# A change to a kernel

A Trainium2 kernel in Tile for eight cores. Each change is traced through the code before it is run; then its result is given, and at the end why.

## The inputs

From the reference program:

~~~python
D_MODEL = 1024
BATCH = 1
SEQ = 512
DEPTH = 1
N_ATTN_HEADS = 8
ATTN_HEAD_DIM = 64
ATTN_WIDTH = N_ATTN_HEADS * ATTN_HEAD_DIM
Q_BLOCK = 128
FORGET_BIAS_OFFSET = 3.0
N_SGU_GROUPS = 8
SGU_GROUP_DIM = 64
SGU_WIDTH = N_SGU_GROUPS * SGU_GROUP_DIM
CHUNK = 128
N_BRANCHES = 2
D_FF = 2816
RMS_EPS = 1e-6
LN_EPS = 1e-5
IN_SIZES = (ATTN_WIDTH, ATTN_WIDTH, ATTN_WIDTH, N_ATTN_HEADS, SGU_WIDTH, SGU_WIDTH, N_BRANCHES * D_MODEL)
IN_WIDTH = sum(IN_SIZES)
SPLIT_POINTS = tuple(sum(IN_SIZES[:i + 1]) for i in range(len(IN_SIZES) - 1))
kernel_name = "macaron_fox_sgu_gated_hybrid"
_drawn_inputs = setup_float32
def setup_float32(seed: int = 0) -> dict:
    key = jax.random.key(0)
    ks = jax.random.split(key, 20)
    f32 = jnp.float32
    def nrm(k, shape, scale):
        return jax.random.normal(k, shape, f32) * scale
    L = DEPTH
    return {
        "x": nrm(ks[0], (BATCH, SEQ, D_MODEL), 1.0),
        "ffn1_norm": 1.0 + nrm(ks[1], (L, D_MODEL), 0.05),
        "ffn1_w_in": nrm(ks[2], (L, D_MODEL, 2 * D_FF), D_MODEL ** -0.5),
        "ffn1_w_out": nrm(ks[3], (L, D_FF, D_MODEL), D_FF ** -0.5),
        "mix_norm": 1.0 + nrm(ks[4], (L, D_MODEL), 0.05),
        "w_in": nrm(ks[5], (L, D_MODEL, IN_WIDTH), D_MODEL ** -0.5),
        "b_forget": FORGET_BIAS_OFFSET + nrm(ks[6], (L, N_ATTN_HEADS), 0.1),
        "b_gate": nrm(ks[7], (L, N_BRANCHES * D_MODEL), 0.1),
        "sgu_ln_gain": 1.0 + nrm(ks[8], (L, SGU_WIDTH), 0.05),
        "sgu_ln_bias": nrm(ks[9], (L, SGU_WIDTH), 0.05),
        "sgu_w_spatial": nrm(ks[10], (L, N_SGU_GROUPS, CHUNK, CHUNK), CHUNK ** -0.5),
        "sgu_b_spatial": 1.0 + nrm(ks[11], (L, N_SGU_GROUPS, CHUNK), 0.1),
        "w_up_attn": nrm(ks[12], (L, ATTN_WIDTH, D_MODEL), ATTN_WIDTH ** -0.5),
        "w_up_sgu": nrm(ks[13], (L, SGU_WIDTH, D_MODEL), SGU_WIDTH ** -0.5),
        "w_out": nrm(ks[14], (L, D_MODEL, D_MODEL), D_MODEL ** -0.5),
        "ffn2_norm": 1.0 + nrm(ks[15], (L, D_MODEL), 0.05),
        "ffn2_w_in": nrm(ks[16], (L, D_MODEL, 2 * D_FF), D_MODEL ** -0.5),
        "ffn2_w_out": nrm(ks[17], (L, D_FF, D_MODEL), D_FF ** -0.5),
        "final_norm": 1.0 + nrm(ks[18], (D_MODEL,), 0.05),
    }
def setup_float32(seed=0):
    import zlib
    import numpy as np
    out = dict(_drawn_inputs(seed))
    spreads = {}
    factors = {'b_forget': 53.872,
     'b_gate': 3.461,
     'sgu_ln_gain': 5.337,
     'sgu_ln_bias': 5.196,
     'ffn2_norm': 3.132}
    for name, (base, spread) in spreads.items():
        noise = np.random.default_rng([zlib.crc32(name.encode()), seed]).standard_normal(out[name].shape)
        drawn = base * np.exp(spread * noise) if base else spread * noise
        out[name] = __import__('jax').numpy.asarray(drawn.astype(out[name].dtype))
    for name, factor in factors.items():
        out[name] = (out[name] * factor).astype(out[name].dtype)
    return out
def setup_inputs():
    return {k: jnp.asarray(v).astype(jnp.bfloat16) for k, v in setup_float32(0).items()}
~~~

## The kernel

This version passes the check below.

~~~python
from concourse import mybir
import concourse.bass as bass
from concourse.masks import make_identity
AX = ("core_a", "core_b", "hbm")
F32 = mybir.dt.float32
BF = mybir.dt.bfloat16
ACT = mybir.ActivationFunctionType
OP = mybir.AluOpType
AXX = mybir.AxisListType.X
G = [list(range(8))]
WJ = [128, 128, 96]
HID = 352
def input_shard_spec():
    return {
        "ffn1_w_out": (None, AX, None),
        "ffn2_w_out": (None, AX, None),
        "sgu_w_spatial": (None, AX, None, None),
        "sgu_b_spatial": (None, AX, None),
        "sgu_ln_gain": (None, AX),
        "sgu_ln_bias": (None, AX),
        "b_forget": (None, AX),
    }
def kernel(tc, ins, outs):
    nc = tc.nc
    out = outs[0][0]
    V, S, P, T, SP = nc.vector, nc.scalar, nc.gpsimd, nc.tensor, nc.sync
    pid = nc.sync.partition_id()
    ET = mybir.EngineType
    from contextlib import ExitStack
    with ExitStack() as es:
        cst = es.enter_context(tc.sbuf_pool(name="cst", bufs=1))
        wk = es.enter_context(tc.sbuf_pool(name="wk", bufs=2))
        ps = es.enter_context(tc.psum_pool(name="ps", bufs=8))
        es.enter_context(tc.manual_schedule(engines={ET.PE, ET.Activation, ET.DVE, ET.SP, ET.Pool}))
        def bank(dtype=F32, n=512):
            return ps.tile([128, n], dtype, name="bank", tag="bank")
        def dep(inst, name):
            tc.add_manual_dep(inst.ins, name, mybir.DependencyInfo(
                mybir.DependencyClass.Sync, mybir.DependencyReason.DATA), reason="load order")
        x = ins["x"][0]
        X0 = cst.tile([128, 8192], BF, name="X0", tag="X0")
        xr = []
        w1 = cst.tile([128, 8, 2, HID], BF, name="w1", tag="wi")
        def win_view(w):
            return w.rearrange("(k p) (two n) -> p k two n", p=128, two=2)
        w1v, w2v = win_view(ins["ffn1_w_in"][0]), win_view(ins["ffn2_w_in"][0])
        for t in range(4):
            xt = X0[:, t * 1024:(t + 1) * 1024]
            (S if t < 2 else SP).dma_start(out=xt, in_=x[t * 128:(t + 1) * 128, :])
            xr.append(xt)
            for k in ((), (0, 1), (2,), (3, 4, 5, 6, 7))[t]:
                SP.dma_start(out=w1[:, k], in_=w1v[:, k, :, bass.ds(pid * HID, HID)])
        warm = cst.tile([128, 512], BF, name="warm")
        V.memset(warm[:], 0.0)
        vec1 = cst.tile([8, 128], BF, name="vec1")
        S.dma_start(out=vec1[:], in_=ins["ffn1_norm"][0].rearrange("(k p) -> k p", p=128))
        def load_wout(nm, w):
            tt = cst.tile([128, 3, 1024], BF, name=nm, tag="wo")
            i_ = SP.dma_start(out=tt[:, 0:2, :], in_=w[0:256, :].rearrange("(j p) n -> p j n", p=128))
            SP.dma_start(out=tt[0:96, 2, :], in_=w[256:352, :])
            return tt, i_
        w1o, _ = load_wout("w1o", ins["ffn1_w_out"][0])
        xo = cst.tile([128, 4, 128], BF, name="xo")
        SP.dma_start(out=xo[:], in_=x.rearrange("(t p) n -> p t n", p=128)[:, :, bass.ds(pid * 128, 128)])
        own4 = cst.tile([4, 128], BF, name="own4")
        SP.dma_start(out=own4[0:2, :], in_=ins["b_gate"][0].rearrange("(two n) -> two n", two=2)[:, bass.ds(pid * 128, 128)])
        SP.dma_start(out=own4[2:3, :], in_=ins["mix_norm"][:, bass.ds(pid * 128, 128)])
        SP.dma_start(out=own4[3:4, :], in_=ins["ffn2_norm"][:, bass.ds(pid * 128, 128)])
        wsp = cst.tile([128, 128], BF, name="wsp")
        SP.dma_start(out=wsp[:], in_=ins["sgu_w_spatial"][0, 0])
        rows1 = cst.tile([1, 320], BF, name="rows1")
        SP.dma_start(out=rows1[:, 0:128], in_=ins["sgu_b_spatial"][0])
        SP.dma_start(out=rows1[:, 128:192], in_=ins["sgu_ln_gain"][0].unsqueeze(0))
        SP.dma_start(out=rows1[:, 192:256], in_=ins["sgu_ln_bias"][0].unsqueeze(0))
        SP.dma_start(out=rows1[:, 256:257], in_=ins["b_forget"][0].unsqueeze(0))
        win = ins["w_in"][0].rearrange("(k p) n -> p k n", p=128)
        wvf = cst.tile([128, 8, 130], BF, name="wvf")
        wqk = cst.tile([128, 8, 128], BF, name="wqk")
        wu = cst.tile([128, 8, 64], BF, name="wu")
        wga = cst.tile([128, 8, 128], BF, name="wga")
        wgs = cst.tile([128, 8, 128], BF, name="wgs")
        wup = cst.tile([128, 8, 128], BF, name="wup")
        wout = cst.tile([128, 8, 128], BF, name="wout")
        g4b = cst.tile([128, 128], BF, name="g4b")
        SP.dma_start(out=wvf[:, :, 0:64], in_=win[:, :, bass.ds(pid * 64 + 1024, 64)])
        SP.dma_start(out=wvf[:, :, 64:128], in_=win[:, :, bass.ds(pid * 64 + 2056, 64)])
        SP.dma_start(out=wvf[:, :, 128:129], in_=win[:, :, bass.ds(pid + 1536, 1)])
        SP.dma_start(out=wqk[:, :, 0:64], in_=win[:, :, bass.ds(pid * 64, 64)])
        SP.dma_start(out=wqk[:, :, 64:128], in_=win[:, :, bass.ds(pid * 64 + 512, 64)])
        SP.dma_start(out=wu[:], in_=win[:, :, bass.ds(pid * 64 + 1544, 64)])
        SP.dma_start(out=wga[:], in_=win[:, :, bass.ds(pid * 128 + 2568, 128)])
        SP.dma_start(out=wgs[:], in_=win[:, :, bass.ds(pid * 128 + 3592, 128)])
        late = []
        def late_load(f):
            late.append(f)
        def up_load(hh):
            v_ = ins[("w_up_attn", "w_up_sgu")[hh]][0].rearrange("(r p) n -> p r n", p=64)
            return SP.dma_start(out=wup[hh * 64:hh * 64 + 64], in_=v_[:, :, bass.ds(pid * 128, 128)])
        w2ov = ins["ffn2_w_out"][0]
        late_load(lambda: [up_load(0), up_load(1)])
        late_load(lambda: [SP.dma_start(out=wout[:], in_=ins["w_out"][0].rearrange("(r p) n -> p r n", p=128)[
            :, :, bass.ds(pid * 128, 128)])])
        for k in range(0, 8, 2):
            late_load(lambda k=k: [SP.dma_start(out=w2[:, k_], in_=w2v[:, k_, :, bass.ds(pid * HID, HID)])
                                   for k_ in (k, k + 1)])
        late_load(lambda: [SP.dma_start(out=w2o[:, 0:2, :], in_=w2ov[0:256, :].rearrange("(j p) n -> p j n", p=128))])
        late_load(lambda: [SP.dma_start(out=w2o[0:96, 2, :], in_=w2ov[256:352, :]),
                           SP.dma_start(out=g4b[:], in_=ins["final_norm"][bass.ds(pid * 128, 128)].partition_broadcast(128))])
        def load_after(name, n=1):
            for i in range(n):
                if late:
                    for inst in late.pop(0)():
                        dep(inst, name)
        ident = cst.tile([128, 128], BF, name="ident")
        make_identity(nc, ident[:])
        identf = cst.tile([128, 128], F32, name="identf")
        P.tensor_copy(identf[:], ident[:])
        onesf = cst.tile([128, 128], F32, name="onesf")
        P.memset(onesf[:], 1.0)
        mhalf = cst.tile([128, 4], F32, name="mhalf")
        P.memset(mhalf[:], -0.5)
        halfI = cst.tile([128, 128], BF, name="halfI")
        quarI = cst.tile([128, 128], BF, name="quarI")
        onem = cst.tile([128, 1], BF, name="onem")
        negf = cst.tile([128, 128], F32, name="negf")
        one1 = cst.tile([1, 1], F32, name="one1")
        oneb = cst.tile([1, 128], BF, name="oneb")
        onec = cst.tile([128, 1], BF, name="onec")
        eps6 = cst.tile([128, 1], F32, name="eps6")
        tri = cst.tile([128, 128], F32, name="tri")
        cmask = cst.tile([128, 128], BF, name="cmask")
        wspm = cst.tile([128, 128], BF, name="wspm")
        P.memset(one1[:], 1.0)
        def constants():
            P.tensor_scalar(halfI[:], ident[:], 0.5, None, OP.mult)
            P.tensor_scalar(quarI[:], ident[:], 0.25, None, OP.mult)
            P.memset(onem[:], 1.0 / 1024)
            P.memset(negf[:], -1.0)
            P.memset(oneb[:], 1.0)
            P.memset(onec[:], 1.0)
            P.memset(eps6[:], 1e-6)
            P.memset(tri[:], 1.0)
            P.affine_select(out=tri[:], in_=tri[:], compare_op=OP.is_ge, fill=0.0, base=0,
                            pattern=[[1, 128]], channel_multiplier=-1)
            P.memset(cmask[:], 0.0)
            P.affine_select(out=cmask[:], in_=cmask[:], compare_op=OP.is_ge, fill=1e30, base=0,
                            pattern=[[-1, 128]], channel_multiplier=1)
            P.affine_select(out=wspm[:], in_=wsp[:], compare_op=OP.is_ge, fill=0.0, base=0,
                            pattern=[[-1, 128]], channel_multiplier=1)
        junk = cst.tile([1, 8], F32, name="junk")
        def table(func):
            S.activation(junk[:, 0:1], one1[:], func)
        def new(nm, shape, dt=F32):
            return cst.tile(shape, dt, name=nm)
        H2 = range(2)
        rcv1 = [new(f"rcv1{h}", [128, 8, 256], BF) for h in H2]
        hg1a = [new(f"hg1a{h}", [128, 8, 256], BF) for h in H2]
        st1a = [new(f"st1a{h}", [128, 8, 2]) for h in H2]
        lsa = [new(f"lsa{h}", [128, 8, 4]) for h in H2]
        ra = [new(f"ra{h}", [128, 8, 256], BF) for h in H2]
        mga = [new(f"mga{h}", [128, 8, 256], BF) for h in H2]
        hg2a = [new(f"hg2a{h}", [128, 8, 256], BF) for h in H2]
        st2a = [new(f"st2a{h}", [128, 8, 2]) for h in H2]
        rcv2 = [new(f"rcv2{t}", [128, 8, 128], BF) for t in range(4)]
        fin = [new(f"fin{t}", [128, 8, 65]) for t in range(4)]
        cc = es.enter_context(tc.collective(
            replica_groups=G, sems=26,
            shared_outs=[b[:] for b in rcv1 + hg1a + st1a + lsa + mga + hg2a + st2a + rcv2 + fin]
            + [ra[h][q * 64:q * 64 + 64] for h in H2 for q in range(2)]))
        sems = list(cc.sems)
        def send(dst, y, gather):
            i0 = len(nc.cur_bb.bb.instructions)
            sem = sems.pop(0)
            if gather:
                inc = cc.remote_dma_broadcast_einops(dst, y, remote_sem=sem, repeat="R p f -> S p R f")
            else:
                inc = cc.remote_dma_broadcast_einops(dst, y, remote_sem=sem, rearrange="R p S f -> S p R f")
            cc.wait_inc(sem, inc, acquire=[dst])
            return nc.cur_bb.bb.instructions[i0].name
        table(ACT.Silu)
        pw = bank()
        for _ in range(6):
            T.matmul(pw[:], lhsT=warm[:, 0:128], rhs=warm[:], start=True, stop=True)
        xg = X0[:, 4096:8192].rearrange("p (k r) -> p k r", k=8)
        ss = cst.tile([128, 4], F32, name="ss")
        pv_ = bank(BF, 1024)
        T.transpose(pv_[:, 0:8], vec1[:], ident[0:8, 0:8])
        g1 = cst.tile([128, 8], F32, name="g1")
        V.tensor_copy(g1[:], pv_[:, 0:8])
        def sq_act(t):
            jk = wk.tile([128, 1024], BF, name="jk", tag="tg")
            S.activation(jk[:], xr[t], ACT.Square, accum_out=ss[:, t:t + 1])
        def sq_dve(t):
            jk3 = wk.tile([128, 1024], BF, name="jk3", tag="sb")
            V.tensor_tensor_reduce(jk3[:], xr[t], xr[t], 1.0, 0.0, OP.mult, OP.add, ss[:, t:t + 1])
        def turn_x0(h, pts, t):
            for k in range(8):
                o = (k % 4) * 256 + t * 128
                T.transpose(pts[k // 4][:, o:o + 128], xr[2 * h + t][:, k * 128:(k + 1) * 128], ident[:])
        def turn_x1(h, pts):
            for k in range(8):
                src = pts[k // 4][:, (k % 4) * 256:(k % 4 + 1) * 256]
                dst = xg[:, k, h * 256:(h + 1) * 256]
                if k % 2 == 0:
                    V.tensor_scalar(dst, src, g1[:, k:k + 1], None, OP.mult)
                else:
                    S.activation(dst, src, ACT.Copy, scale=g1[:, k:k + 1])
        def rows_rstd(nm, h, mean):
            rq = new(f"rq{nm}{h}", [128, 2])
            if nm == "1":
                V.tensor_scalar(rq[:], mean, 1.0 / 1024, 1e-6, OP.mult, OP.add)
            else:
                V.tensor_scalar(rq[:], mean, 1e-6, None, OP.add)
            rr = new(f"rr{nm}{h}", [128, 2])
            P.tensor_tensor(rr[:], rq[:], mhalf[:, 0:2], OP.pow)
            return rr
        def spread(nm, h, rr):
            pb = bank()
            for t in range(2):
                dg = wk.tile([128, 128], F32, name="dg", bufs=4)
                V.tensor_scalar(dg[:], identf[:], rr[:, t:t + 1], None, OP.mult)
                T.matmul(pb[:, t * 128:(t + 1) * 128], lhsT=onesf[:], rhs=dg[:], start=True, stop=True)
            rs = new(f"rs{nm}{h}", [128, 256])
            S.copy(rs[:], pb[:, 0:256])
            return rs
        def evac(nm, h, j, pg, pu, rs, tanh):
            w = WJ[j]
            t1 = wk.tile([128, 256], F32, name="t1")
            V.tensor_tensor(t1[0:w], pg[0:w], rs[0:w], OP.mult)
            s1 = wk.tile([128, 256], BF, name="s1")
            if tanh:
                S.activation(s1[0:w], t1[0:w], ACT.Tanh, scale=0.5)
            else:
                S.activation(s1[0:w], t1[0:w], ACT.Silu)
            t2 = wk.tile([128, 256], BF, name="t2")
            V.tensor_tensor(t2[0:w], pu[0:w], rs[0:w], OP.mult)
            hd = new(f"{nm}h{h}{j}", [128, 256], BF)
            if tanh:
                t3 = wk.tile([128, 256], BF, name="t3")
                V.tensor_tensor(t3[0:w], t1[0:w], t2[0:w], OP.mult)
                V.scalar_tensor_tensor(hd[0:w], s1[0:w], 1.0, t3[0:w], OP.add, OP.mult)
            else:
                V.tensor_tensor(hd[0:w], s1[0:w], t2[0:w], OP.mult)
            return hd
        def in_j(w, j, rhs):
            p = bank()
            for g in range(2):
                for k in range(8):
                    T.matmul(p[0:WJ[j], g * 256:(g + 1) * 256], lhsT=w[:, k, g, j * 128:j * 128 + WJ[j]],
                             rhs=rhs(k), start=k == 0, stop=k == 7)
            return p[:, 0:256], p[:, 256:512]
        def out1(h, hid, dst, cts):
            for c in cts:
                po = bank()
                for kk in range(2):
                    k = 2 * c + kk
                    for j in range(3):
                        w = WJ[j]
                        T.matmul(po[:, kk * 256:(kk + 1) * 256], lhsT=w1o[0:w, j, k * 128:(k + 1) * 128],
                                 rhs=hid[j][0:w, :], start=j == 0, stop=j == 2)
                src = po[:].rearrange("p (s r) -> p s r", s=2)
                if c % 2 == 0:
                    V.tensor_copy(dst[:, 2 * c:2 * c + 2, :], src)
                else:
                    S.copy(dst[:, 2 * c:2 * c + 2, :], src)
        def stat_send(h, hT, dst, nm):
            sq = wk.tile([128, 256], BF, name="sq")
            S.activation(sq[:], hT, ACT.Square)
            pst = bank()
            for t in range(2):
                T.matmul(pst[:, t:t + 1], lhsT=sq[:, t * 128:(t + 1) * 128], rhs=onem[:], start=True, stop=True)
            st = new(f"st{nm}{h}", [128, 2])
            V.tensor_copy(st[:], pst[:, 0:2])
            return send(dst, st[:], True)
        def summed(nm, h, src):
            sm = new(f"sm{nm}{h}", [128, src.shape[2]])
            V.tensor_reduce(sm[:], src.rearrange("p r f -> p f r"), AXX, OP.add)
            return sm
        nbf = cst.tile([128, 1], F32, name="nbf")
        own = cst.tile([128, 4], F32, name="own")
        hbg = cst.tile([128, 4], F32, name="hbg")
        g2, g3 = own[:, 2:3], own[:, 3:4]
        hg3 = hbg[:, 3:4]
        lngb = cst.tile([128, 64], F32, name="lngb")
        wsT = cst.tile([128, 128], BF, name="wsT")
        wsum = cst.tile([1, 128], F32, name="wsum")
        lbf = cst.tile([1, 64], F32, name="lbf")
        Bc = cst.tile([128, 128], BF, name="Bc")
        xoT = cst.tile([128, 512], F32, name="xoT")
        xog = cst.tile([128, 512], F32, name="xog")
        def prep0():
            pb = bank()
            T.matmul(pb[:, 0:4], lhsT=own4[:], rhs=ident[0:4, 0:4], start=True, stop=True)
            T.matmul(pb[:, 4:5], lhsT=oneb[:], rhs=rows1[:, 256:257], start=True, stop=True)
            T.matmul(pb[:, 64:128], lhsT=oneb[:], rhs=rows1[:, 128:192], start=True, stop=True)
            V.tensor_copy(own[:], pb[:, 0:4])
            V.tensor_scalar(nbf[:], pb[:, 4:5], -1.0, None, OP.mult)
            V.tensor_scalar(hbg[:], own[:], 0.5, None, OP.mult)
            V.tensor_copy(lngb[:], pb[:, 64:128])
            pt = bank(BF, 1024)
            for t in range(4):
                T.transpose(pt[:, t * 128:(t + 1) * 128], xo[:, t, :], ident[:])
            T.transpose(pt[:, 512:640], wspm[:], ident[:])
            S.copy(xoT[:], pt[:, 0:512])
            V.tensor_scalar(xog[:], pt[:, 0:512], g2, None, OP.mult)
            V.tensor_copy(wsT[:], pt[:, 512:640])
            V.tensor_copy(lbf[:], rows1[:, 192:256])
        def prep1():
            pws = bank()
            T.matmul(pws[0:1, 0:128], lhsT=onec[:], rhs=wsT[:], start=True, stop=True)
            V.tensor_copy(wsum[:], pws[0:1, 0:128])
        def prep2():
            pB = bank()
            T.matmul(pB[64:128, 0:128], lhsT=lbf[:], rhs=wsum[:], start=True, stop=False)
            T.matmul(pB[64:128, 0:128], lhsT=oneb[:, 0:64], rhs=rows1[:, 0:128], start=False, stop=True)
            S.copy(Bc[64:128], pB[64:128, 0:128])
        pts0 = [bank(BF, 1024) for _ in range(2)]
        turn_x0(0, pts0, 0)
        turn_x0(0, pts0, 1)
        turn_x1(0, pts0)
        sq_act(0)
        sq_dve(1)
        rr1 = [rows_rstd("1", 0, ss[:, 0:2]), None]
        constants()
        rs1 = [None, None]
        accA = [(bank(), bank()) for _ in range(3)]
        for k in range(8):
            for j in range(3):
                for g in range(2):
                    T.matmul(accA[j][g][0:WJ[j], 0:256], lhsT=w1[:, k, g, j * 128:j * 128 + WJ[j]],
                             rhs=xg[:, k, 0:256], start=k == 0, stop=k == 7)
            if k == 2:
                pts1 = [bank(BF, 1024) for _ in range(2)]
                turn_x0(1, pts1, 0)
            if k == 3:
                turn_x0(1, pts1, 1)
                turn_x1(1, pts1)
                sq_act(2)
                sq_dve(3)
            if k == 5:
                rs1[0] = spread("1", 0, rr1[0])
                rr1[1] = rows_rstd("1", 1, ss[:, 2:4])
        hid1 = [[], []]
        for j in range(3):
            hid1[0].append(evac("f1", 0, j, accA[j][0][:, 0:256], accA[j][1][:, 0:256], rs1[0], False))
        xB = lambda k: xg[:, k, 256:512]
        pB0 = in_j(w1, 0, xB)
        rs1[1] = spread("1", 1, rr1[1])
        pB1 = in_j(w1, 1, xB)
        hid1[1].append(evac("f1", 1, 0, *pB0, rs1[1], False))
        y1 = [new(f"y1{h}", [128, 8, 256], BF) for h in H2]
        out1(0, hid1[0], y1[0], range(4))
        i_ = send(rcv1[0][:], y1[0][:], False)
        load_after(i_, 2)
        hid1[1].append(evac("f1", 1, 1, *pB1, rs1[1], False))
        pB2 = in_j(w1, 2, xB)
        hid1[1].append(evac("f1", 1, 2, *pB2, rs1[1], False))
        prep0()
        prep1()
        prep2()
        st = [dict(), dict()]
        def red1(h):
            pr = bank()
            for q in range(8):
                T.matmul(pr[:, 0:256], lhsT=halfI[:], rhs=rcv1[h][:, q, :], start=q == 0, stop=q == 7)
            hg = new(f"hg1{h}", [128, 256], BF)
            V.scalar_tensor_tensor(hg[:], pr[:, 0:256], g2, xog[:, h * 256:(h + 1) * 256], OP.mult, OP.add)
            i_ = send(hg1a[h][:], hg[:], True)
            load_after(i_)
            h1 = new(f"h1{h}", [128, 256])
            V.tensor_tensor(h1[:], pr[:, 0:256], xoT[:, h * 256:(h + 1) * 256], OP.add)
            st[h]["h1"] = h1
            stat_send(h, h1[:], st1a[h][:], "1")
        kT = new("kT", [64, 512], BF)
        cbs = new("cbs", [128, 512])
        vr = new("vr", [128, 4, 64], BF)
        sp = new("sp", [128, 4])
        def proj_rows(h):
            d = st[h]
            d["prow"] = p = bank()
            for t in range(2):
                for k in range(8):
                    T.matmul(p[:, t * 256:t * 256 + 129], lhsT=hg1a[h][:, k, t * 128:(t + 1) * 128], rhs=wvf[:, k, 0:129],
                             start=k == 0, stop=k == 7)
        def proj_cols(h):
            d = st[h]
            d["pqk"] = p = bank()
            for k in range(8):
                T.matmul(p[:, 0:256], lhsT=wqk[:, k, :], rhs=hg1a[h][:, k, :], start=k == 0, stop=k == 7)
            d["pu"] = p = bank()
            for k in range(8):
                T.matmul(p[64:128, 0:256], lhsT=wu[:, k, :], rhs=hg1a[h][:, k, :], start=k == 0, stop=k == 7)
        def proj_gates(h):
            d = st[h]
            d["pg"] = p = bank()
            for gi, w in enumerate((wga, wgs)):
                for k in range(8):
                    T.matmul(p[:, gi * 256:(gi + 1) * 256], lhsT=w[:, k, :], rhs=hg1a[h][:, k, :],
                             start=k == 0, stop=k == 7)
        def rstd2(h):
            d = st[h]
            d["rr"] = rows_rstd("2", h, summed("2", h, st1a[h][:])[:])
        def mix_in(h):
            d = st[h]
            rr, p = d["rr"], d["prow"].rearrange("p (t c) -> p t c", t=2)
            ft = new(f"ft{h}", [128, 2])
            V.scalar_tensor_tensor(ft[:], p[:, :, 128], -1.0, rr[:], OP.mult, OP.mult)
            S.activation(sp[:, 2 * h:2 * h + 2], ft[:], ACT.Softplus, bias=nbf[:])
            table(ACT.Gelu)
            d["rs"] = rs = spread("2", h, rr)
            gv = d["gv"] = new(f"gv{h}", [128, 2, 64])
            lst = new(f"lst{h}", [128, 4])
            for t in range(2):
                S.activation(gv[:, t, :], p[:, t, 64:128], ACT.Gelu, scale=rr[:, t:t + 1], accum_out=lst[:, t:t + 1])
            tu = wk.tile([128, 256], F32, name="tu")
            V.tensor_tensor(tu[64:128], d["pu"][64:128, 0:256], rs[64:128], OP.mult)
            d["gu"] = gu = new(f"gu{h}", [128, 256], BF)
            S.activation(gu[64:128], tu[64:128], ACT.Gelu)
            table(ACT.Exp)
            jv = wk.tile([128, 64], F32, name="jv")
            for t in range(2):
                V.tensor_tensor_reduce(jv[:], gv[:, t, :], gv[:, t, :], 1.0, 0.0, OP.mult, OP.add, lst[:, 2 + t:3 + t])
            send(lsa[h][:], lst[:], True)
            qT = d["qT"] = new(f"qT{h}", [64, 256], BF)
            V.scalar_tensor_tensor(qT[:], d["pqk"][0:64, 0:256], -0.125, rs[0:64], OP.mult, OP.mult)
            V.tensor_tensor(kT[:, h * 256:(h + 1) * 256], d["pqk"][64:128, 0:256], rs[64:128], OP.mult)
            V.tensor_tensor(vr[:, 2 * h:2 * h + 2, :], p[:, :, 0:64], rr[:].unsqueeze(2).to_broadcast([128, 2, 64]), OP.mult)
            gm = new(f"gm{h}", [128, 256])
            if h == 0:
                V.tensor_scalar(gm[:, 0:128], tri[:], sp[:, 0:1], None, OP.mult)
                V.tensor_scalar(gm[:, 128:256], tri[:], sp[:, 1:2], sp[:, 0:1], OP.mult, OP.add)
                pre = d["pre"] = new("pre", [128, 2])
                V.tensor_tensor(pre[:, 0:1], sp[:, 0:1], sp[:, 1:2], OP.add)
            else:
                pre = st[0]["pre"]
                V.tensor_tensor(pre[:, 1:2], pre[:, 0:1], sp[:, 2:3], OP.add)
                for t in range(2):
                    V.tensor_scalar(gm[:, t * 128:(t + 1) * 128], tri[:], sp[:, 2 + t:3 + t], pre[:, t:t + 1], OP.mult, OP.add)
            d["gm"] = gm
        def attend0(h):
            d = st[h]
            pcb = bank()
            for t in range(2):
                T.matmul(pcb[:, t * 128:(t + 1) * 128], lhsT=negf[:], rhs=d["gm"][:, t * 128:(t + 1) * 128],
                         start=True, stop=True)
            V.tensor_copy(cbs[:, h * 256:(h + 1) * 256], pcb[:, 0:256])
            d["pS"] = {}
            for tt in (1, 0):
                t = 2 * h + tt
                w = (t + 1) * 128
                pS = bank()
                T.matmul(pS[:, 0:w], lhsT=d["qT"][:, tt * 128:(tt + 1) * 128], rhs=kT[:, 0:w], start=True, stop=False)
                T.matmul(pS[:, t * 128:w], lhsT=ident[:], rhs=cmask[:], start=False, stop=True)
                d["pS"][tt] = pS
            d["e"] = {}
            for tt in (1, 0):
                w = (2 * h + tt + 1) * 128
                sb = wk.tile([128, 512], F32, name="sb")
                nm = wk.tile([128, 1], F32, name="nm", bufs=4)
                V.tensor_tensor_reduce(sb[:, 0:w], d["pS"][tt][:, 0:w], cbs[:, 0:w], 1.0, 3e38, OP.add, OP.min, nm[:])
                pe = wk.tile([128, 512], BF, name="pe")
                sm = wk.tile([128, 1], F32, name="sm", bufs=4)
                S.activation(pe[:, 0:w], sb[:, 0:w], ACT.Exp, bias=nm[:], scale=-1.0, accum_out=sm[:])
                d["e"][tt] = (pe, sm)
        def attend1(h):
            d = st[h]
            d["pt"] = {}
            for tt in (1, 0):
                t = 2 * h + tt
                w = (t + 1) * 128
                pe, sm = d["e"][tt]
                rm = wk.tile([128, 1], F32, name="rm", bufs=4)
                V.reciprocal(rm[:], sm[:])
                pn = wk.tile([128, 512], BF, name="pn")
                V.tensor_scalar(pn[:, 0:w], pe[:, 0:w], rm[:], None, OP.mult)
                pt = bank(BF, 1024)
                for k in range(t + 1):
                    T.transpose(pt[:, k * 128:(k + 1) * 128], pn[:, k * 128:(k + 1) * 128], ident[:])
                PT = wk.tile([128, 512], BF, name="PT")
                S.copy(PT[:, 0:w], pt[:, 0:w])
                d["pt"][tt] = PT
        def attend2(h):
            d = st[h]
            pA = bank()
            for tt in (1, 0):
                t = 2 * h + tt
                for k in range(t + 1):
                    T.matmul(pA[0:64, tt * 128:(tt + 1) * 128], lhsT=vr[:, k, :],
                             rhs=d["pt"][tt][:, k * 128:(k + 1) * 128], start=k == 0, stop=k == t)
            d["aT"] = aT = new(f"aT{h}", [128, 256], BF)
            V.tensor_copy(aT[0:64], pA[0:64, 0:256])
            i_ = send(ra[h][0:64], aT[0:64], True)
            load_after(i_)
        def sgu0(h):
            d = st[h]
            ls = summed("l", h, lsa[h][:])
            mu = new(f"mu{h}", [128, 2])
            V.tensor_scalar(mu[:], ls[:, 0:2], 1.0 / 512, None, OP.mult)
            mu2 = new(f"mu2{h}", [128, 2])
            V.tensor_tensor(mu2[:], mu[:], mu[:], OP.mult)
            var = new(f"var{h}", [128, 2])
            V.scalar_tensor_tensor(var[:], ls[:, 2:4], 1.0 / 512, mu2[:], OP.mult, OP.subtract)
            V.tensor_scalar(var[:], var[:], 1e-5, None, OP.add)
            rv = new(f"rv{h}", [128, 2])
            P.tensor_tensor(rv[:], var[:], mhalf[:, 0:2], OP.pow)
            zA = new(f"zA{h}", [128, 2, 64])
            for t in range(2):
                V.scalar_tensor_tensor(zA[:, t, :], d["gv"][:, t, :], mu[:, t:t + 1], lngb[:], OP.subtract, OP.mult)
            d["zb"] = zb = new(f"zb{h}", [128, 2, 64], BF)
            V.tensor_tensor(zb[:], zA[:], rv[:].unsqueeze(2).to_broadcast([128, 2, 64]), OP.mult)
        def sgu1(h):
            d = st[h]
            zb = d["zb"]
            pm = bank()
            T.matmul(pm[64:128, 0:256], lhsT=ident[64:128, 64:128],
                     rhs=Bc[64:128].unsqueeze(1).to_broadcast([64, 2, 128]), start=True, stop=False)
            for n in range(2):
                T.matmul(pm[64:128, n * 128:(n + 1) * 128], lhsT=zb[:, n, :], rhs=wsT[:], start=False, stop=n == 1)
            V.tensor_tensor(d["aT"][64:128], pm[64:128, 0:256], d["gu"][64:128], OP.mult)
            i_ = send(ra[h][64:128], d["aT"][64:128], True)
            load_after(i_)
        def gates(h):
            d = st[h]
            tg = wk.tile([128, 2, 256], F32, name="tg")
            V.tensor_tensor(tg[:], d["pg"][:].rearrange("p (g r) -> p g r", g=2),
                            d["rs"][:].unsqueeze(1).to_broadcast([128, 2, 256]), OP.mult)
            th = d["th"] = new(f"th{h}", [128, 2, 256])
            for gi in range(2):
                S.activation(th[:, gi, :], tg[:, gi, :], ACT.Tanh, bias=hbg[:, gi:gi + 1], scale=0.5)
        def up(h):
            d = st[h]
            pu = [bank(), bank()]
            for r in range(8):
                for q in range(2):
                    T.matmul(pu[q][:, 0:256], lhsT=wup[q * 64:q * 64 + 64, r, :], rhs=ra[h][q * 64:q * 64 + 64, r, :],
                             start=r == 0, stop=r == 7)
            m = []
            for q in range(2):
                mq = wk.tile([128, 256], F32, name=f"m{q}")
                V.scalar_tensor_tensor(mq[:], d["th"][:, q, :], 1.0, pu[q][:, 0:256], OP.add, OP.mult)
                m.append(mq)
            mg = new(f"mg{h}", [128, 256], BF)
            V.tensor_tensor(mg[:], m[0][:], m[1][:], OP.add)
            i_ = send(mga[h][:], mg[:], True)
            load_after(i_)
            h1g = d["h1g"] = new(f"h1g{h}", [128, 256])
            V.tensor_scalar(h1g[:], d["h1"][:], g3, None, OP.mult)
        def mix_out(h):
            d = st[h]
            ph = bank()
            for k in range(8):
                T.matmul(ph[:, 0:256], lhsT=wout[:, k, :], rhs=mga[h][:, k, :], start=k == 0, stop=k == 7)
            hg = new(f"hg2{h}", [128, 256], BF)
            V.scalar_tensor_tensor(hg[:], ph[:, 0:256], hg3, d["h1g"][:], OP.mult, OP.add)
            i_ = send(hg2a[h][:], hg[:], True)
            load_after(i_)
            h2 = d["h2"] = new(f"h2{h}", [128, 256])
            V.scalar_tensor_tensor(h2[:], ph[:, 0:256], 0.5, d["h1"][:], OP.mult, OP.add)
            stat_send(h, h2[:], st2a[h][:], "2")
        def rstd3(h):
            d = st[h]
            d["rr3"] = rows_rstd("3", h, summed("3", h, st2a[h][:])[:])
        def residual(h):
            d = st[h]
            pres = bank()
            for t in range(2):
                T.transpose(pres[:, t * 128:(t + 1) * 128], d["h2"][:, t * 128:(t + 1) * 128], identf[:])
            d["h2r"] = h2r = new(f"h2r{h}", [128, 2, 128])
            S.copy(h2r[:], pres[:, 0:256].rearrange("p (t n) -> p t n", t=2))
        def ffn2_in(h, j):
            d = st[h]
            d.setdefault("acc", {})[j] = in_j(w2, j, lambda k: hg2a[h][:, k, :])
        def ffn2_evac(h, j):
            d = st[h]
            if j == 0:
                d["rs3"] = spread("3", h, d["rr3"])
            d.setdefault("hid", []).append(evac("f2", h, j, *d["acc"][j], d["rs3"], True))
        X1 = cst.tile([128, 8192], BF, name="X1", tag="X0")
        y2 = [X1[:, t * 1024:(t + 1) * 1024] for t in range(4)]
        res = [X1[:, (t + 4) * 1024:(t + 5) * 1024].rearrange("p (s f) -> p s f", s=8) for t in range(4)]
        def ffn2_out(t):
            hid, tt = st[t // 2]["hid"], t % 2
            for h in range(2):
                p = bank()
                for j in range(3):
                    w = WJ[j]
                    T.matmul(p[:], lhsT=hid[j][0:w, tt * 128:(tt + 1) * 128], rhs=w2o[0:w, j, h * 512:(h + 1) * 512],
                             start=j == 0, stop=j == 2)
                if h == 0:
                    V.tensor_copy(y2[t][:, 0:512], p[:])
                else:
                    S.copy(y2[t][:, 512:1024], p[:])
            send(rcv2[t][:], y2[t][:].rearrange("p (s f) -> p s f", s=8), False)
        def post2(t):
            pr = bank()
            for q in range(8):
                T.matmul(pr[:, 0:128], lhsT=quarI[:], rhs=rcv2[t][:, q, :], start=q == 0, stop=q == 7)
            hb = new(f"hb{t}", [128, 65])
            h3 = wk.tile([128, 128], F32, name="h3")
            V.tensor_tensor(h3[:], pr[:, 0:128], st[t // 2]["h2r"][:, t % 2, :], OP.add)
            jk = wk.tile([128, 128], BF, name="jk2")
            S.activation(jk[:], h3[:], ACT.Square, accum_out=hb[:, 64:65])
            V.tensor_tensor(hb[:, 0:64].bitcast(BF), h3[:], g4b[:], OP.mult)
            send(fin[t][:], hb[:], True)
        def final(t):
            sm = wk.tile([128, 1], F32, name="fs")
            V.tensor_reduce(sm[:], fin[t][:, :, 64], AXX, OP.add)
            sq = wk.tile([128, 1], F32, name="fq")
            S.activation(sq[:], sm[:], ACT.Sqrt, bias=eps6[:], scale=1.0 / 1024)
            rc = wk.tile([128, 1], F32, name="fr")
            V.reciprocal(rc[:], sq[:])
            V.tensor_scalar(res[t][:], fin[t][:, :, 0:64].bitcast(BF), rc[:], None, OP.mult)
            SP.dma_start(out=out[t * 128:(t + 1) * 128, :], in_=X1[:, (t + 4) * 1024:(t + 5) * 1024])
        w2 = cst.tile([128, 8, 2, HID], BF, name="w2", tag="wi")
        red1(0)
        table(ACT.Softplus)
        out1(1, hid1[1], y1[1], range(4))
        w2o = cst.tile([128, 3, 1024], BF, name="w2o", tag="wo")
        i_ = send(rcv1[1][:], y1[1][:], False)
        load_after(i_)
        proj_rows(0)
        rstd2(0)
        proj_cols(0)
        mix_in(0)
        red1(1)
        attend0(0)
        proj_gates(0)
        attend1(0)
        attend2(0)
        sgu0(0)
        sgu1(0)
        gates(0)
        table(ACT.Softplus)
        rstd2(1)
        proj_rows(1)
        proj_cols(1)
        mix_in(1)
        up(0)
        attend0(1)
        proj_gates(1)
        attend1(1)
        mix_out(0)
        attend2(1)
        sgu0(1)
        sgu1(1)
        gates(1)
        rstd3(0)
        for j in range(3):
            ffn2_in(0, j)
            ffn2_evac(0, j)
            if j == 0:
                up(1)
            if j == 2:
                mix_out(1)
        residual(0)
        ffn2_out(0)
        ffn2_out(1)
        load_after(i_, 9)
        rstd3(1)
        for j in range(3):
            ffn2_in(1, j)
            ffn2_evac(1, j)
            if j == 0:
                post2(0)
            if j == 1:
                post2(1)
        table(ACT.Sqrt)
        residual(1)
        ffn2_out(2)
        ffn2_out(3)
        final(0)
        final(1)
        post2(2)
        post2(3)
        final(2)
        final(3)
~~~

## The check

Each version is built for the chip and then run in the instruction-level simulator with its race detector on. The run must end, and the outputs must be finite and agree with the reference within bounds. A version can fail by a data race, a semaphore race, a deadlock, NaN or inf, wrong values, a read of memory that it has not written, or a refusal by the build. The simulator fills memory that was never written with NaN and refuses most reads of bytes that still belong to an earlier tile. Tile gives a tile its slot at its first write; tiles of one tag take their slots in the order in which the code first writes them, while other ready work may be reordered; a deadlock over slots is found when the kernel is built.

## Change 1, to the kernel above

~~~diff
--- before.py
+++ after.py
@@ -214,12 +214,17 @@
             rr = new(f"rr{nm}{h}", [128, 2])
             P.tensor_tensor(rr[:], rq[:], mhalf[:, 0:2], OP.pow)
             return rr
-        def spread(nm, h, rr):
-            pb = bank()
+        def diag(rr):
+            dgs = []
             for t in range(2):
                 dg = wk.tile([128, 128], F32, name="dg", bufs=4)
                 V.tensor_scalar(dg[:], identf[:], rr[:, t:t + 1], None, OP.mult)
-                T.matmul(pb[:, t * 128:(t + 1) * 128], lhsT=onesf[:], rhs=dg[:], start=True, stop=True)
+                dgs.append(dg)
+            return dgs
+        def spread(nm, h, dgs):
+            pb = bank()
+            for t in range(2):
+                T.matmul(pb[:, t * 128:(t + 1) * 128], lhsT=onesf[:], rhs=dgs[t][:], start=True, stop=True)
             rs = new(f"rs{nm}{h}", [128, 256])
             S.copy(rs[:], pb[:, 0:256])
             return rs
@@ -263,9 +268,11 @@
                     V.tensor_copy(dst[:, 2 * c:2 * c + 2, :], src)
                 else:
                     S.copy(dst[:, 2 * c:2 * c + 2, :], src)
-        def stat_send(h, hT, dst, nm):
+        def squared(hT):
             sq = wk.tile([128, 256], BF, name="sq")
-            S.activation(sq[:], hT, ACT.Square)
+            S.activation(sq[:], hT[:], ACT.Square)
+            return sq
+        def stat_send(h, sq, dst, nm):
             pst = bank()
             for t in range(2):
                 T.matmul(pst[:, t:t + 1], lhsT=sq[:, t * 128:(t + 1) * 128], rhs=onem[:], start=True, stop=True)
@@ -332,21 +339,23 @@
             if k == 2:
                 pts1 = [bank(BF, 1024) for _ in range(2)]
                 turn_x0(1, pts1, 0)
-            if k == 3:
+                dg0 = diag(rr1[0])
+            if k == 4:
                 turn_x0(1, pts1, 1)
+                rs1[0] = spread("1", 0, dg0)
                 turn_x1(1, pts1)
-                sq_act(2)
-                sq_dve(3)
-            if k == 5:
-                rs1[0] = spread("1", 0, rr1[0])
-                rr1[1] = rows_rstd("1", 1, ss[:, 2:4])
         hid1 = [[], []]
         for j in range(3):
             hid1[0].append(evac("f1", 0, j, accA[j][0][:, 0:256], accA[j][1][:, 0:256], rs1[0], False))
+            if j == 0:
+                sq_act(2)
+                sq_dve(3)
+                rr1[1] = rows_rstd("1", 1, ss[:, 2:4])
+        dg1 = diag(rr1[1])
         xB = lambda k: xg[:, k, 256:512]
         pB0 = in_j(w1, 0, xB)
-        rs1[1] = spread("1", 1, rr1[1])
         pB1 = in_j(w1, 1, xB)
+        rs1[1] = spread("1", 1, dg1)
         hid1[1].append(evac("f1", 1, 0, *pB0, rs1[1], False))
         y1 = [new(f"y1{h}", [128, 8, 256], BF) for h in H2]
         out1(0, hid1[0], y1[0], range(4))
@@ -355,9 +364,6 @@
         hid1[1].append(evac("f1", 1, 1, *pB1, rs1[1], False))
         pB2 = in_j(w1, 2, xB)
         hid1[1].append(evac("f1", 1, 2, *pB2, rs1[1], False))
-        prep0()
-        prep1()
-        prep2()
         st = [dict(), dict()]
         def red1(h):
             pr = bank()
@@ -370,7 +376,9 @@
             h1 = new(f"h1{h}", [128, 256])
             V.tensor_tensor(h1[:], pr[:, 0:256], xoT[:, h * 256:(h + 1) * 256], OP.add)
             st[h]["h1"] = h1
-            stat_send(h, h1[:], st1a[h][:], "1")
+            st[h]["sq"] = squared(h1)
+        def red1b(h):
+            stat_send(h, st[h]["sq"], st1a[h][:], "1")
         kT = new("kT", [64, 512], BF)
         cbs = new("cbs", [128, 512])
         vr = new("vr", [128, 4, 64], BF)
@@ -403,28 +411,30 @@
         def mix_in(h):
             d = st[h]
             rr, p = d["rr"], d["prow"].rearrange("p (t c) -> p t c", t=2)
+            dgs = diag(rr)
+            gv = d["gv"] = new(f"gv{h}", [128, 2, 64])
+            lst = new(f"lst{h}", [128, 4])
+            for t in range(2):
+                S.activation(gv[:, t, :], p[:, t, 64:128], ACT.Gelu, scale=rr[:, t:t + 1], accum_out=lst[:, t:t + 1])
             ft = new(f"ft{h}", [128, 2])
             V.scalar_tensor_tensor(ft[:], p[:, :, 128], -1.0, rr[:], OP.mult, OP.mult)
-            S.activation(sp[:, 2 * h:2 * h + 2], ft[:], ACT.Softplus, bias=nbf[:])
-            table(ACT.Gelu)
-            d["rs"] = rs = spread("2", h, rr)
-            gv = d["gv"] = new(f"gv{h}", [128, 2, 64])
-            lst = new(f"lst{h}", [128, 4])
-            for t in range(2):
-                S.activation(gv[:, t, :], p[:, t, 64:128], ACT.Gelu, scale=rr[:, t:t + 1], accum_out=lst[:, t:t + 1])
+            d["rs"] = rs = spread("2", h, dgs)
+            jv = wk.tile([128, 64], F32, name="jv")
+            for t in range(2):
+                V.tensor_tensor_reduce(jv[:], gv[:, t, :], gv[:, t, :], 1.0, 0.0, OP.mult, OP.add, lst[:, 2 + t:3 + t])
+            send(lsa[h][:], lst[:], True)
             tu = wk.tile([128, 256], F32, name="tu")
             V.tensor_tensor(tu[64:128], d["pu"][64:128, 0:256], rs[64:128], OP.mult)
             d["gu"] = gu = new(f"gu{h}", [128, 256], BF)
             S.activation(gu[64:128], tu[64:128], ACT.Gelu)
+            S.activation(sp[:, 2 * h:2 * h + 2], ft[:], ACT.Softplus, bias=nbf[:])
             table(ACT.Exp)
-            jv = wk.tile([128, 64], F32, name="jv")
-            for t in range(2):
-                V.tensor_tensor_reduce(jv[:], gv[:, t, :], gv[:, t, :], 1.0, 0.0, OP.mult, OP.add, lst[:, 2 + t:3 + t])
-            send(lsa[h][:], lst[:], True)
             qT = d["qT"] = new(f"qT{h}", [64, 256], BF)
             V.scalar_tensor_tensor(qT[:], d["pqk"][0:64, 0:256], -0.125, rs[0:64], OP.mult, OP.mult)
             V.tensor_tensor(kT[:, h * 256:(h + 1) * 256], d["pqk"][64:128, 0:256], rs[64:128], OP.mult)
             V.tensor_tensor(vr[:, 2 * h:2 * h + 2, :], p[:, :, 0:64], rr[:].unsqueeze(2).to_broadcast([128, 2, 64]), OP.mult)
+        def forget(h):
+            d = st[h]
             gm = new(f"gm{h}", [128, 256])
             if h == 0:
                 V.tensor_scalar(gm[:, 0:128], tri[:], sp[:, 0:1], None, OP.mult)
@@ -436,14 +446,13 @@
                 V.tensor_tensor(pre[:, 1:2], pre[:, 0:1], sp[:, 2:3], OP.add)
                 for t in range(2):
                     V.tensor_scalar(gm[:, t * 128:(t + 1) * 128], tri[:], sp[:, 2 + t:3 + t], pre[:, t:t + 1], OP.mult, OP.add)
-            d["gm"] = gm
-        def attend0(h):
-            d = st[h]
             pcb = bank()
             for t in range(2):
-                T.matmul(pcb[:, t * 128:(t + 1) * 128], lhsT=negf[:], rhs=d["gm"][:, t * 128:(t + 1) * 128],
+                T.matmul(pcb[:, t * 128:(t + 1) * 128], lhsT=negf[:], rhs=gm[:, t * 128:(t + 1) * 128],
                          start=True, stop=True)
             V.tensor_copy(cbs[:, h * 256:(h + 1) * 256], pcb[:, 0:256])
+        def attend0(h):
+            d = st[h]
             d["pS"] = {}
             for tt in (1, 0):
                 t = 2 * h + tt
@@ -452,6 +461,8 @@
                 T.matmul(pS[:, 0:w], lhsT=d["qT"][:, tt * 128:(tt + 1) * 128], rhs=kT[:, 0:w], start=True, stop=False)
                 T.matmul(pS[:, t * 128:w], lhsT=ident[:], rhs=cmask[:], start=False, stop=True)
                 d["pS"][tt] = pS
+        def attend0b(h):
+            d = st[h]
             d["e"] = {}
             for tt in (1, 0):
                 w = (2 * h + tt + 1) * 128
@@ -556,7 +567,9 @@
             load_after(i_)
             h2 = d["h2"] = new(f"h2{h}", [128, 256])
             V.scalar_tensor_tensor(h2[:], ph[:, 0:256], 0.5, d["h1"][:], OP.mult, OP.add)
-            stat_send(h, h2[:], st2a[h][:], "2")
+            d["sq"] = squared(h2)
+        def mix_out_b(h):
+            stat_send(h, st[h]["sq"], st2a[h][:], "2")
         def rstd3(h):
             d = st[h]
             d["rr3"] = rows_rstd("3", h, summed("3", h, st2a[h][:])[:])
@@ -573,7 +586,7 @@
         def ffn2_evac(h, j):
             d = st[h]
             if j == 0:
-                d["rs3"] = spread("3", h, d["rr3"])
+                d["rs3"] = spread("3", h, diag(d["rr3"]))
             d.setdefault("hid", []).append(evac("f2", h, j, *d["acc"][j], d["rs3"], True))
         X1 = cst.tile([128, 8192], BF, name="X1", tag="X0")
         y2 = [X1[:, t * 1024:(t + 1) * 1024] for t in range(4)]
@@ -611,40 +624,57 @@
             V.reciprocal(rc[:], sq[:])
             V.tensor_scalar(res[t][:], fin[t][:, :, 0:64].bitcast(BF), rc[:], None, OP.mult)
             SP.dma_start(out=out[t * 128:(t + 1) * 128, :], in_=X1[:, (t + 4) * 1024:(t + 5) * 1024])
+        def warmth(n):
+            pw = bank()
+            for _ in range(n):
+                T.matmul(pw[:, 0:256], lhsT=warm[:, 0:128], rhs=warm[:, 0:256], start=True, stop=True)
+        prep0()
         w2 = cst.tile([128, 8, 2, HID], BF, name="w2", tag="wi")
+        warmth(6)
         red1(0)
-        table(ACT.Softplus)
-        out1(1, hid1[1], y1[1], range(4))
+        table(ACT.Gelu)
+        prep1()
+        out1(1, hid1[1], y1[1], (0, 1))
+        red1b(0)
+        prep2()
+        out1(1, hid1[1], y1[1], (2, 3))
         w2o = cst.tile([128, 3, 1024], BF, name="w2o", tag="wo")
         i_ = send(rcv1[1][:], y1[1][:], False)
         load_after(i_)
+        rstd2(0)
         proj_rows(0)
-        rstd2(0)
         proj_cols(0)
         mix_in(0)
         red1(1)
+        red1b(1)
         attend0(0)
+        forget(0)
+        attend0b(0)
         proj_gates(0)
         attend1(0)
         attend2(0)
         sgu0(0)
         sgu1(0)
         gates(0)
-        table(ACT.Softplus)
+        table(ACT.Gelu)
         rstd2(1)
         proj_rows(1)
         proj_cols(1)
         mix_in(1)
+        attend0(1)
         up(0)
-        attend0(1)
+        forget(1)
+        attend0b(1)
         proj_gates(1)
         attend1(1)
         mix_out(0)
         attend2(1)
+        mix_out_b(0)
         sgu0(1)
         sgu1(1)
         gates(1)
         rstd3(0)
+        load_after(i_, 9)
         for j in range(3):
             ffn2_in(0, j)
             ffn2_evac(0, j)
@@ -653,9 +683,9 @@
             if j == 2:
                 mix_out(1)
         residual(0)
+        mix_out_b(1)
         ffn2_out(0)
         ffn2_out(1)
-        load_after(i_, 9)
         rstd3(1)
         for j in range(3):
             ffn2_in(1, j)
~~~

### Trace

1. The diff, hunk by hunk.
   - `spread` splits: `diag(rr)` makes two `dg` tiles (pool `wk`, `bufs=4`) on VectorE; `spread(nm, h, dgs)` keeps the `bank()`, two matmuls and `S.copy`.
   - `stat_send` splits: `squared(hT)` writes `sq` (`wk`, two slots); `stat_send` takes `sq`.
   - The first FFN loop: `diag(rr1[0])` at `k == 2`; at `k == 4` come `turn_x0(1, pts1, 1)`, `spread`, `turn_x1(1, pts1)`. `sq_act(2)`, `sq_dve(3)` and `rows_rstd` move into the evac loop.
   - `spread("1", 1, dg1)` moves after `pB1`.
   - `prep0/1/2` move to the main sequence; `red1` splits off `red1b`.
   - `mix_in` is reordered; `forget` takes the `gm` and `pcb` work; `attend0` splits off `attend0b`.
   - `mix_out` splits off `mix_out_b`; `ffn2_evac` calls `diag` inline.
   - `warmth(6)` takes a bank; the main sequence is reordered; `load_after(i_, 9)` moves earlier.

2. `diag`. `dg` has four slots and at most two pairs exist before use. `dg0` is written at `k == 2` and read at `k == 4`; `dg1` is written after the evac loop and read after `pB1`. `rr1[0]` comes from `P.tensor_tensor(... OP.pow)`, issued before the loop. Both operands of `V.tensor_scalar` are SBUF tiles. Closed.

3. Banks in the first FFN loop. The pool is `ps` with `bufs=8`, one tag "bank", each tile one bank.
   - Before the loop: `pw` has no reader beyond its own matmuls; `pv_` is read by `V.tensor_copy(g1[:], pv_[:, 0:8])`; `pts0` is read by `turn_x1(0, pts0)`. All four can be released on instructions already issued.
   - At `k = 0`: six `accA` tiles receive first writes. Their readers are `evac("f1", 0, j, ...)`, after the loop. Six held.
   - At `k = 2`: `turn_x0(1, pts1, 0)` writes `pts1[0]` for k 0 to 3 and `pts1[1]` for k 4 to 7. Eight held.
   - At `k = 3`: nothing now. The old code read `pts1` here through `turn_x1`, before the next `bank()`.
   - At `k = 4`: `turn_x0(1, pts1, 1)` writes both tiles again. Then `rs1[0] = spread("1", 0, dg0)` takes `pb = bank()` and issues `T.matmul(pb[:, t * 128:(t + 1) * 128], lhsT=onesf[:], ...)`. That is a ninth tile.

4. Question: can any of the eight be free when `pb` is first written?
   - An `accA` tile is freed only after `evac`, whose first line multiplies by `rs[0:w]`, that is `rs1[0]`. This is produced by `S.copy(rs[:], pb[:, 0:256])`, which needs `pb`. Those tiles also await matmuls for k 4 to 7 (k 4's are issued just before this point, 5 to 7 after it on the PE). No `accA` slot can come.
   - A `pts1` tile is freed after `turn_x1(1, pts1)`. Its even k are on VectorE, its odd k on ScalarE: `pts1[0]` is read by `S.activation` for k 1 and 3, `pts1[1]` for k 5 and 7. Both tiles need ScalarE.

5. Question: can these ScalarE reads run before `S.copy(rs, pb)`? The code places `S.copy` inside `spread`, ahead of `turn_x1`. The kernel enters `tc.manual_schedule(engines={ET.PE, ET.Activation, ET.DVE, ET.SP, ET.Pool})`, which names ScalarE and TensorE, so their streams are read as following the written order. The Trainium skill's PSUM page states that ScalarE and VectorE queues are strict FIFO, so an activation queued behind a waiting copy does not pass it. The chain is then:
   - PE matmul into `pb` waits for a `pts1` release;
   - that release waits for `S.activation` of `turn_x1`;
   - that activation stands behind `S.copy` of `pb`;
   - `S.copy` waits for the PE matmul into `pb`.
   This is a closed ring. VectorE's half of `turn_x1` may finish, but it frees neither tile alone. A scheduler free to lift the ready activations over the copy would escape it; the printed manual schedule speaks against that.

6. Evac hunk. `sq_act(2)` writes `jk`, tag "tg"; `sq_dve(3)` writes `jk3`, tag "sb"; `ss` columns 2 and 3 are written before `rows_rstd("1", 1, ss[:, 2:4])`. `pB0` and `pB1` add two banks and `pb` a third, after all `accA` readers. No fault.

7. `prep0` runs before `red1(0)`, which reads `xog`, `xoT` and `g2`; `prep1` writes `wsum` before `prep2`, and `Bc` precedes `sgu1`. `wsT` and `lbf` come from `prep0`. `warmth` writes one bank with no reader and reads the zeroed `warm`. Written before read throughout.

8. `mix_in` and attention. `sp` is written in `mix_in(h)` before `forget(h)`; `cbs` is written in `forget(h)` before `attend0b(h)` reads it. For h = 1, `attend0(1)` holds two `pS` banks, `up(0)` two more, `forget(1)` one: five at most with the projections already read. `gu` and `gv` keep their consumers. `red1b(1)` adds one short-lived bank.

9. Sends. The calls count 2+2+2+2+4+2+2+2+4+4 = 26, matching `sems=26`; each pops its own semaphore. `st1a` is sent in `red1b` before `rstd2`, and `st2a` in `mix_out_b` before `rstd3`, for both halves. `sq` has one tile pending between `squared` and its send. These balance.

10. Late loads. There are 8 entries. Pops: 2, then `red1(0)`, the `rcv1[1]` send, `red1(1)`, `attend2(0)`, `sgu1(0)`, `up(0)`: 8. `w2` is defined before the third and `w2o` before the seventh. The moved `load_after(i_, 9)` finds the list empty.

11. Weighing: the one fault found is the ninth bank at `k == 4`, asked for before the eight held ones can be read, with `S.copy` ahead of the releasing activations. It depends on no data and is met early, on every run that keeps the written engine order. The forecast is a deadlock over PSUM slots, likely found when the kernel is built. The remaining doubt is whether ScalarE's order could be changed by the builder.

Verdict before the run: it deadlocks (chance of passing: 8 in 100).

### Result

The version deadlocked.

~~~text
concourse.bass_interp.DeadlockException: Deadlock detected!
Tile bank_337 (needed by I-338, InstMatmult from kernel.py::227) is waiting for a slot of tag 'bank' (without tag= or offset=, a tile's tag is its name) of pool 'ps' (bufs=8); all of that tag's slots are held by bank_279, bank_280, bank_281, bank_282, bank_283, bank_284, bank_303, bank_304.
If the tiles on a line above must be live at the same time, raise bufs= for their tag or give some of them another tag.
Core 0, ins I-339, InstMatmult from kernel.py::227 deadlocked waiting for instruction I-338, InstMatmult from kernel.py::227 to start in instruction I-339
Core 0, ins I-341, InstTensorCopy from kernel.py::229 deadlocked waiting for instruction I-339, InstMatmult from kernel.py::227 to complete in instruction I-341
Core 0, ins I-341, InstTensorCopy from kernel.py::229 deadlocked waiting for instruction I-338, InstMatmult from kernel.py::227 to complete in instruction I-341
Core 0, ins I-343, InstActivation from kernel.py::207 deadlocked waiting for instruction I-341, InstTensorCopy from kernel.py::229 to start in instruction I-343
Core 0, ins I-344, InstTensorScalarPtr from kernel.py::205 deadlocked waiting for instruction I-343, InstActivation from kernel.py::207 to complete in instruction I-344
Core 0, ins I-345, InstActivation from kernel.py::207 deadlocked waiting for instruction I-344, InstTensorScalarPtr from kernel.py::205 to complete in instruction I-345
Core 0, ins I-345, InstActivation from kernel.py::207 deadlocked waiting for instruction I-343, InstActivation from kernel.py::207 to start in instruction I-345
Core 0, ins I-346, InstTensorScalarPtr from kernel.py::205 deadlocked waiting for instruction I-344, InstTensorScalarPtr from kernel.py::205 to start in instruction I-346
Core 0, ins I-347, InstActivation from kernel.py::207 deadlocked waiting for instruction I-346, InstTensorScalarPtr from kernel.py::205 to complete in instruction I-347
[cut]
~~~

## Trying a fix

Steps 3 to 5 found it: `bank_337` is `pb`, `bank_279` to `bank_284` are `accA`, `bank_303` and `bank_304` are `pts1`. I-341 is the `S.copy` at line 229, which holds back I-343, a line 207 activation. `turn_x1(1, pts1)` must precede `spread`.

~~~diff
--- before.py
+++ after.py
@@ -343,6 +343,6 @@
             if k == 4:
                 turn_x0(1, pts1, 1)
+                turn_x1(1, pts1)
                 rs1[0] = spread("1", 0, dg0)
-                turn_x1(1, pts1)
         hid1 = [[], []]
         for j in range(3):
~~~

The readers of `pts1` now precede `S.copy` and need only transposes already issued, so a slot frees for `pb` while `accA` keeps six. `evac` still finds `rs1[0]` written. No bank or SBUF byte is added. Later phases appear to stay within eight banks, and the 26 sends and 8 late loads balance. What remains is a fault in the reordered mixing phase that the early deadlock hid. Chance of passing: 90 in 100.

The patched version passed the check.

The run confirms that moving `turn_x1(1, pts1)` ahead of `spread` cures the deadlock, and no second fault showed; the patched version was not run on a chip. The split and the `k == 4` placement stay. Given up is the early `S.copy` ahead of the activations; the PE's matmuls for k 5 still stand behind a `spread` that waits for `pts1`. The other hunks passed together, none tested alone. The code shows no other place to mend.

## Why change 1 failed

The rule, from the slot line of the message, the `bufs=8` of the pool and the manual schedule: when all eight slots of "bank" are held under a manual schedule that lists these engines, the reads that free one must stand, on their engine, ahead of whatever waits for the ninth tile. The kernel before the change kept to it: it had `turn_x1(1, pts1)` at `k == 3` and `spread` only at `k == 5`.

On a chip. The build stops while the instructions are being ordered, so no program exists and nothing reaches a chip.

The trace in hindsight. The forecast was right, by the true cause. Steps 3 to 5 decided it. Step 5 rested on a reading of `tc.manual_schedule`; the message bears it out, since I-343 waits for I-341 to start.

Step 5 is false in "VectorE's half of `turn_x1` may finish": I-344, a `TensorScalarPtr` of that half, waits for the activation I-343 to complete, and I-346 waits for I-344 to start. So VectorE stalls as well, likely because Tile serializes two engines on one bank.

The doubt left in step 11, whether ScalarE's order could be changed, is settled: it was not. The trace named no second fault, and the patched version showed none.

To carry over. When a change under a manual schedule moves or adds a producer that takes a new PSUM bank, or moves the reads that free a held one, count the banks held at the new tile's first write. If none is free, check that the reads which free one, and whatever those reads wait for, stand on their engines ahead of everything that waits for the new tile, such as its evacuation copy.
